# A change to a kernel

A Trainium2 kernel in Tile. Each change is traced through the code before it is run; then its result is given, and at the end why.

## The inputs

From the reference program:

~~~python
D_MODEL = 1024
BATCH = 1
SEQ = 1024
DEPTH = 1
CHUNK = 128
A_GROUPS = 8
A_WIDTH = 512
A_HEAD = A_WIDTH // A_GROUPS
B_WIDTH = 512
CONV_WIDTH = 3
C_WIDTH = 512
POOL_WINDOWS = (2, 4, 8, 16)
C_GROUP = C_WIDTH // len(POOL_WINDOWS)
IN_TOTAL = 3 * A_WIDTH + 4 * B_WIDTH + 2 * C_WIDTH + 3 * D_MODEL
RMS_EPS = 1e-6
LN_EPS = 1e-5
kernel_name = "hybrid_gmlp_shortconv_pool_gated_merge"
_first_inputs = setup_inputs
_narrow_inputs = setup_inputs
_drawn_inputs = setup_inputs
def setup_inputs(seed: int = 0) -> dict:
    key = jax.random.key(seed)
    ks = jax.random.split(key, 20)
    f32 = jnp.float32
    n = lambda k, shape: jax.random.normal(k, shape, dtype=f32)
    return {
        "x": n(ks[0], (BATCH, SEQ, D_MODEL)),
        "norm_g": 1.0 + 0.02 * n(ks[1], (DEPTH, D_MODEL)),
        "w_in": n(ks[2], (DEPTH, D_MODEL, IN_TOTAL)) * D_MODEL ** -0.5,
        "ln_g": 1.0 + 0.02 * n(ks[3], (DEPTH, A_WIDTH)),
        "ln_b": 0.02 * n(ks[4], (DEPTH, A_WIDTH)),
        "w_s": n(ks[5], (DEPTH, A_GROUPS, CHUNK, CHUNK)) * CHUNK ** -0.5,
        "b_s": 1.0 + 0.1 * n(ks[6], (DEPTH, A_GROUPS, CHUNK)),
        "conv_w": n(ks[7], (DEPTH, CONV_WIDTH, B_WIDTH)) * CONV_WIDTH ** -0.5,
        "conv_b": 0.02 * n(ks[8], (DEPTH, B_WIDTH)),
        "w_pool": n(ks[9], (DEPTH, len(POOL_WINDOWS), C_GROUP, C_GROUP)) * C_GROUP ** -0.5,
        "pool_scale": 1.0 + 0.02 * n(ks[10], (DEPTH, C_WIDTH)),
        "w_pa": n(ks[11], (DEPTH, A_WIDTH, D_MODEL)) * A_WIDTH ** -0.5,
        "w_pb": n(ks[12], (DEPTH, B_WIDTH, D_MODEL)) * B_WIDTH ** -0.5,
        "w_pc": n(ks[13], (DEPTH, C_WIDTH, D_MODEL)) * C_WIDTH ** -0.5,
        "w_o": n(ks[14], (DEPTH, D_MODEL, D_MODEL)) * D_MODEL ** -0.5,
        "final_g": 1.0 + 0.02 * n(ks[15], (D_MODEL,)),
    }
def setup_inputs(seed=0):
    import zlib
    import numpy as np
    out = dict(_first_inputs(seed))
    spreads = {}
    factors = {'norm_g': 3.328,
     'ln_g': 8.0,
     'ln_b': 8.0,
     'b_s': 2.889,
     'conv_b': 8.0,
     'pool_scale': 8.0,
     'final_g': 2.862}
    for name, (base, spread) in spreads.items():
        noise = np.random.default_rng([zlib.crc32(name.encode()), seed]).standard_normal(out[name].shape)
        drawn = base * np.exp(spread * noise) if base else spread * noise
        out[name] = __import__('jax').numpy.asarray(drawn.astype(out[name].dtype))
    for name, factor in factors.items():
        out[name] = (out[name] * factor).astype(out[name].dtype)
    return out
def setup_inputs(seed=0):
    out = dict(_narrow_inputs(seed))
    wider = {'ln_g': 11.51,
     'ln_b': 11.61,
     'b_s': 3.97,
     'conv_b': 5.62,
     'pool_scale': 5.78,
     'final_g': 3.22}
    for name, times in wider.items():
        mean = out[name].mean()
        out[name] = (mean + times * (out[name] - mean)).astype(out[name].dtype)
    return out
def setup_inputs(seed=0):
    import zlib
    import numpy as np
    out = dict(_drawn_inputs(seed))
    spreads = {}
    factors = {}
    for name, (base, spread) in spreads.items():
        noise = np.random.default_rng([zlib.crc32(name.encode()), seed]).standard_normal(out[name].shape)
        drawn = base * np.exp(spread * noise) if base else spread * noise
        out[name] = __import__('jax').numpy.asarray(drawn.astype(out[name].dtype))
    for name, factor in factors.items():
        out[name] = (out[name] * factor).astype(out[name].dtype)
    return out
~~~

## The kernel

This version passes the check below. Parts that the changes do not touch are left out, as marked.

~~~python
from contextlib import ExitStack
import concourse.bass as bass
import concourse.tile as tile
from concourse import mybir
from concourse.masks import make_identity
from concourse._compat import with_exitstack
F32 = mybir.dt.float32
F32R = mybir.dt.float32r
AF = mybir.ActivationFunctionType
ALU = mybir.AluOpType
P = 128
S = 1024
D = 1024
NT = S // P
KT = D // P
KH = KT // 2
CW = 512
CT = CW // P
HD = 64
GELU_SCALE = 1.5957691216057308
HALF = 512
RMS_EPS = 1e-6
LN_EPS = 1e-5
WINDOWS = (2, 4, 8, 16)
PAD = 16
U_V = 0
U_A = 4
U_B = 12
U_C = 28
U_G = 36
U_P = 60
U_O = 72
N_UNITS = 80
PRODUCTS = (("A11", "B11"), ("A12", "B21"), ("S2", "T2"), ("S3", "T3"),
            ("S1", "T1"), ("A22", "T4"), ("S4", "B22"))
BLOCKS = ("A11", "A12", "A22", "S1", "S2", "S3", "S4")
ORDER_N = (0, 4, 2, 3, 5, 6)
SUB_ORDER = (0, 2, 1, 3, 5, 4, 6)
SUB_BEFORE = {3: 1, 5: 2, 6: 1}
SUB_WITHIN = {0: 1, 4: 1, 2: 1}
PLAIN = 2
AHEAD = 6
RAW_AHEAD = 12
@with_exitstack
def hybrid_layer(ctx: ExitStack, tc: tile.TileContext, x, xt, units, ws, wpool, small, rows, out):
    nc = tc.nc
    const = ctx.enter_context(tc.tile_pool(name="const", bufs=1))
    big = ctx.enter_context(tc.tile_pool(name="big", bufs=1))
    dram = ctx.enter_context(tc.tile_pool(name="dram", bufs=1, space=bass.MemoryType.DRAM))
    psum = ctx.enter_context(tc.tile_pool(name="psum", bufs=8, space=bass.MemoryType.PSUM))
    BUFS = {"h": 14, "wc": 18, "raw": 4, "T": 3, "q": 6, "m": 6}
    def slot(tag, name, shape, dtype=F32):
        return big.tile(list(shape), dtype, name=name, tag=tag, bufs=BUFS[tag])
    def bank(name, shape=(P, HALF)):
        return psum.tile(list(shape), F32, name=name, tag="ps")
    def tsl(i, n=P):
        return slice(i * n, (i + 1) * n)
    def tt(eng, o, a, b, op):
        eng.tensor_tensor(out=o, in0=a, in1=b, op=op)
    def split_to(hi, lo, src, eng=None):
        nc.scalar.copy(out=hi, in_=src)
        tt(eng or nc.vector, lo, src, hi.bitcast(F32), ALU.subtract)
    def mm3(ps, wh, wl, bh, bl, first, last, shared=False):
        nc.tensor.matmul(ps, lhsT=wh, rhs=bh, start=first, stop=False, skip_group_check=shared)
        nc.tensor.matmul(ps, lhsT=wh, rhs=bl, start=False, stop=False, skip_group_check=shared)
        nc.tensor.matmul(ps, lhsT=wl, rhs=bh, start=False, stop=last, skip_group_check=shared)
    tmp = const.tile([P, 3, 3, NT], F32, name="tmp")
    mhalf = const.tile([P, NT], F32, name="mhalf")
    nc.gpsimd.memset(mhalf, -0.5)
    def rsqrt(src, scale, eps, at, dst=None):
        a, r, t = (tmp[:, at[0], e, at[1]] for e in range(3))
        nc.vector.tensor_scalar(out=a, in0=src, scalar1=scale, scalar2=eps, op0=ALU.mult, op1=ALU.add)
        tt(nc.gpsimd, r, a, mhalf[:, :a.shape[-1]], ALU.pow)
        if r.shape[-1] == 1:
            nc.vector.tensor_scalar(out=t, in0=a, scalar1=r, scalar2=r, op0=ALU.mult, op1=ALU.mult)
        else:
            tt(nc.vector, t, r, r, ALU.mult)
            tt(nc.vector, t, t, a, ALU.mult)
        nc.vector.tensor_scalar(out=t, in0=t, scalar1=-0.5, scalar2=1.5, op0=ALU.mult, op1=ALU.add)
        if dst is not None:
            if r.shape[-1] == 1:
                nc.vector.tensor_scalar(out=dst, in0=r, scalar1=t, scalar2=None, op0=ALU.mult)
            else:
                tt(nc.vector, dst, r, t, ALU.mult)
        return r, t
    def gelu(x_, t, eng):
        nc.scalar.activation(out=t, in_=x_, func=AF.Square)
        nc.vector.tensor_scalar(out=t, in0=t, scalar1=0.044715, scalar2=1.0, op0=ALU.mult, op1=ALU.add)
        tt(eng, t, t, x_, ALU.mult)
        nc.scalar.activation(out=t, in_=t, func=AF.Sigmoid, scale=GELU_SCALE)
        tt(eng, x_, x_, t, ALU.mult)
    xs, rawv, wv = {}, {}, {}
    def load_x(half, kk):
        name = f"x{half}_{kk}"
        src = xt[KH * half + kk]
        if half and kk > 1:
            xs[half, kk] = [slot("q", f"{name}_{c}", (P, HALF)) for c in range(2)]
            for c in range(2):
                nc.sync.dma_start(out=xs[half, kk][c], in_=src[:, tsl(c, HALF)])
        else:
            t = slot("m", name, (P, 2, HALF))
            nc.sync.dma_start(out=t, in_=src)
            xs[half, kk] = [t[:, c, :] for c in range(2)]
    def load_v(j):
        rawv[j] = slot("raw", f"rawv{j}", (P, 2, CW))
        nc.sync.dma_start(out=rawv[j], in_=units[U_V + j])
    sm = const.tile([P, 36], F32, name="sm")
    nc.scalar.dma_start(out=sm, in_=small)
    ng, cw, cb, psc, bs = sm[:, 0:8], sm[:, 8:20], sm[:, 20:24], sm[:, 24:28], sm[:, 28:36]
    for kk in range(KH):
        load_x(0, kk)
    for j in range(4):
        load_v(j)
    for kk in range(KH):
        load_x(1, kk)
    warm = const.tile([P, 1], F32, name="warm")
    nc.gpsimd.memset(warm, 1.0)
    nc.scalar.activation(out=warm, in_=warm, func=AF.Gelu_apprx_tanh)
    ident = const.tile([P, P], F32, name="ident")
    make_identity(nc, ident)
    ones = const.tile([P, 1], F32, name="ones")
    nc.gpsimd.memset(ones, 1.0)
    pw = bank("warm_up", (P, KH, P))
    def keep_warm(n, at=None):
        for k in range(n):
            nc.tensor.matmul(pw[:, k % KH, :], lhsT=ident if at is None else at, rhs=ident, start=True, stop=True)
    keep_warm(11)
    cinv = const.tile([P, PAD], F32, name="cinv")
    for t in range(PAD):
        nc.gpsimd.memset(cinv[:, t:t + 1], 1.0 / (t + 1))
    norms = const.tile([P, 4, NT], F32, name="norms")
    mv = const.tile([P, NT, 2], F32, name="mv")
    stats = const.tile([P, NT, 6], F32, name="stats")
    hb = {}
    for name in BLOCKS:
        hb[name] = tuple(slot("h", f"{name}{c}", (P, KH, HALF), F32R) for c in "hl")
    v_dram = dram.tile([P, NT, CW], F32, name="v_dram")
    parts, squared, row = {}, {}, {}
    def squares(half, kk):
        for c in range(2):
            sq = slot("T", f"sq{half}_{kk}_{c}", (P, HALF))
            nc.scalar.activation(out=sq, in_=xs[half, kk][c], func=AF.Square)
            if half in squared:
                tt(nc.vector, squared[half], squared[half], sq, ALU.add)
            else:
                squared[half] = sq
    def roots(half, warm=0):
        at = slice(KH * half, KH * half + KH)
        ss = bank(f"ss{half}", (P, KH))
        for i in range(KH):
            nc.tensor.matmul(ss[:, i:i + 1], lhsT=squared[half][:, tsl(i)], rhs=ones, start=True, stop=True)
        keep_warm(warm, squared[half][:, 0:P])
        rsqrt(ss, 1.0 / D, RMS_EPS, (0, at), norms[:, 1, at])
    def as_row(half, warm=0):
        row[half] = bank(f"row{half}")
        for i in range(KH):
            e = KH * half + i
            nc.tensor.transpose(out=row[half][:, tsl(i)], in_=norms[:, 1, e:e + 1].to_broadcast([P, P]), identity=ident)
        keep_warm(warm, squared[half][:, 0:P])
    def scaled(half, kk):
        for c in range(2):
            k = kk + KH * c
            o = xs[half, kk][c]
            nc.vector.scalar_tensor_tensor(out=o, in0=o, scalar=ng[:, k:k + 1], in1=row[half], op0=ALU.mult, op1=ALU.mult)
        for c in range(2):
            hi, lo = (z[:, kk, :] for z in hb[("A11", "A12", "S4", "A22")[2 * half + c]])
            split_to(hi, lo, xs[half, kk][c], nc.gpsimd if half and c else nc.vector)
            parts[half, kk + KH * c] = (hi, lo)
    def combine(kk, names):
        (f11, f12), (f21, f22) = xs[0, kk], xs[1, kk]
        for name in names:
            got = f22 if name == "S2" else bank(f"{name}_{kk}")
            a, b, op = {"S1": (f21, f22, ALU.add), "S2": (combos.get(kk), f11, ALU.subtract),
                        "S3": (f11, f21, ALU.subtract), "S4": (f12, f22, ALU.subtract)}[name]
            combos[kk] = got
            tt(nc.vector, got, a, b, op)
            hi, lo = hb[name]
            split_to(hi[:, kk, :], lo[:, kk, :], got)
    combos = {}
    def split_v(j, los):
        for c in range(2):
            k = j + KH * c
            wv[k] = (slot("wc", f"wvh{k}", (P, CW), F32R), slot("wc", f"wvl{k}", (P, CW), F32R))
            nc.scalar.copy(out=wv[k][0], in_=rawv[j][:, c, :])
            if los is not None:
                low_v(j, c, los)
    def low_v(j, c, eng):
        k = j + KH * c
        tt(eng, wv[k][1], rawv[j][:, c, :], wv[k][0].bitcast(F32), ALU.subtract)
    pv = {}
    def project_v(i, ks, first, last):
        if first:
            pv[i] = bank(f"pv{i}")
        for k in ks:
            hi, lo = parts[i // KH, k]
            mm3(pv[i], hi[:, tsl(i % KH)], lo[:, tsl(i % KH)], *wv[k], first and k == ks[0], last and k == ks[-1])
    def gelu_v(i):
        gv = slot("T", f"gv{i}", (P, CW))
        nc.scalar.activation(out=gv, in_=pv[i], func=AF.Gelu_apprx_tanh)
        nc.vector.bn_stats(out=stats[:, i, :], in_=gv)
        nc.vector.bn_aggr(out=mv[:, i, :], in_=stats[:, i, :])
        nc.sync.dma_start(out=v_dram[:, i, :], in_=gv)
    pairs = []
    for kind, j in (("g", 0), ("g", 1), ("g", 2), ("a", 0), ("g", 3), ("a", 1), ("g", 4), ("a", 2), ("g", 5), ("a", 3)):
        u = (U_G if kind == "g" else U_A) + 2 * j
        pairs.append((kind, j, (u, u + 1)))
    for j in range(4):
        pairs.append(("b", j, (U_B + 4 * j, U_B + 4 * j + 1)))
        pairs.append(("bz", j, (U_B + 4 * j + 2, U_B + 4 * j + 3)))
    for j in range(4):
        pairs.append(("c", j, (U_C + 2 * j, U_C + 2 * j + 1)))
        pairs.append(("g", 6 + j, (U_G + 12 + 2 * j, U_G + 13 + 2 * j)))
    for j in range(10, 12):
        pairs.append(("g", j, (U_G + 2 * j, U_G + 2 * j + 1)))
    steps = []
    subs = {p: list(SUB_ORDER) for p in range(PLAIN, len(pairs), 2)}
    def subs_behind(p, r):
        q = p + p % 2
        at = SUB_BEFORE if p % 2 else SUB_WITHIN
        return q, [subs[q].pop(0) for _ in range(at.get(r, 0))] if q in subs else []
    for p in range(len(pairs)):
        for r in ((0, 1) + ORDER_N[1:] if p < PLAIN else ORDER_N):
            steps.append(("n", p, r))
            q, rs = subs_behind(p, r)
            steps += [("j", q, e) for e in rs]
    NP = len(steps)
    raw, T, comb = {}, {}, {}
    def load_raw(u):
        if u not in raw:
            raw[u] = slot("raw", f"raw{u}", (P, 2, HALF))
            nc.sync.dma_start(out=raw[u], in_=units[u])
    def prep(n):
        kind, p, r = steps[n]
        name = PRODUCTS[r][1]
        u0, u1 = pairs[p][2]
        load_raw(u0)
        if kind == "n":
            load_raw(u1)
            b = {"B11": raw[u0][:, 0, :], "B21": raw[u0][:, 1, :], "B12": raw[u1][:, 0, :], "B22": raw[u1][:, 1, :]}
        else:
            v0 = pairs[p + 1][2][0]
            load_raw(v0)
            b = {"B11": raw[u0][:, 1, 0:256], "B21": raw[u0][:, 1, 256:], "B12": raw[v0][:, 1, 0:256],
                 "B22": raw[v0][:, 1, 256:]}
        def add(name, i0, i1, into=None):
            if kind == "n":
                t = bank(f"{name}_{kind}{p}")
            else:
                t = slot("T", f"{name}_{kind}{p}", (P, HALF)) if into is None else into
            if kind == "j" and into is None:
                T[kind, p, name, "rest"] = t[:, 256:]
                t = t[:, 0:256]
            tt(nc.vector if kind == "n" else nc.gpsimd, t, b[i0] if i0 in b else T[kind, p, i0], b[i1] if i1 in b else T[kind, p, i1], ALU.subtract)
            T[kind, p, name] = t
        if r == 4 and kind == "n":
            add("T1", "B12", "B11")
        elif r == 2:
            if kind == "j":
                add("T1", "B12", "B11")
            add("T2", "B22", "T1", T["j", p, "T1", "rest"] if kind == "j" else None)
        elif r == 3:
            add("T3", "B22", "B12")
        elif r == 5:
            add("T4", "B21", "T2", T["j", p, "T3", "rest"] if kind == "j" else None)
        if kind == "n":
            hi = slot("wc", f"ch{n}", (P, HALF), F32R)
            lo = slot("wc", f"cl{n}", (P, HALF), F32R)
            if name in b:
                split_to(hi, lo, b[name], nc.gpsimd)
            else:
                split_to(hi, lo, T[kind, p, name])
            comb[n] = (hi, lo)
        elif r == 0:
            hi = slot("wc", f"ch{n}", (P, HALF), F32R)
            lo = slot("wc", f"cl{n}", (P, HALF), F32R)
            split_to(hi, lo, raw[u0][:, 1, :])
            comb[n] = (hi[:, 0:256], lo[:, 0:256])
            comb[steps.index(("j", p, 1))] = (hi[:, 256:], lo[:, 256:])
        elif r > 1:
            w = slot("wc", f"cj{n}", (P, 2, 256), F32R)
            split_to(w[:, 0, :], w[:, 1, :], b[name] if name in b else T[kind, p, name])
            comb[n] = (w[:, 0, :], w[:, 1, :])
    prepped = [0]
    def ahead(n):
        while prepped[0] < min(n + AHEAD + 1, NP):
            prep(prepped[0])
            prepped[0] += 1
        m = n + RAW_AHEAD
        if m < NP:
            kind, p, _ = steps[m]
            load_raw(pairs[p][2][0])
            load_raw(pairs[p][2][1] if kind == "n" else pairs[p + 1][2][0])
    at_step = [0]
    sub = {}
    def product(want, onto=None, more=False):
        n = at_step[0]
        at_step[0] += 1
        ahead(n)
        kind, p, r = steps[n]
        assert (kind, r) == want
        wh, wl = comb.pop(n)
        ah, al = (hb if kind == "n" else sub)[PRODUCTS[r][0]]
        ps = bank(f"p{n}", (P, HALF) if kind == "n" else (P, 256)) if onto is None else onto
        nk = KH if kind == "n" else KH // 2
        for k in range(nk):
            mm3(ps, wh[:, tsl(k)], wl[:, tsl(k)], ah[:, k, :], al[:, k, :], k == 0 and onto is None,
                k == nk - 1, more or onto is not None)
        return ps
    def cut_again(first):
        hi, lo = hb["A12"]
        at = {"A11": (0, 0), "A12": (2, 0), "A21": (0, 256), "A22": (2, 256)}
        if first:
            f = {}
            for pr in (("A21", "A22"), ("A11", "A12")):
                t = slot("m", f"again_{pr[0]}", (P, 2, 2, 256))
                for e, name in enumerate(pr):
                    k0, c0 = at[name]
                    sub[name] = tuple(z[:, k0:k0 + 2, c0:c0 + 256] for z in (hi, lo))
                    f[name] = t[:, e]
                    tt(nc.vector, f[name], *(z.bitcast(F32) for z in sub[name]), ALU.add)
            for name, i0, i1, op in (("S1", "A21", "A22", ALU.add), ("S2", "S1", "A11", ALU.subtract),
                                     ("S3", "A11", "A21", ALU.subtract), ("S4", "A12", "S2", ALU.subtract)):
                f[name] = slot("q", f"again_{name}", (P, 2, 256)) if name in ("S1", "S2") else f["A21" if name == "S3" else "A12"]
                tt(nc.gpsimd, f[name], f[i0], f[i1], op)
                if name != "S4":
                    sub[name] = tuple(slot("wc", f"{name}{c}_again", (P, 2, 256), F32R) for c in "hl")
                    split_to(*sub[name], f[name])
            sub["f"] = f["S4"]
        else:
            sub["S4"] = sub["A21"]
            split_to(*sub["S4"], sub["f"])
    both, held = {}, {}
    def joint(q, r):
        lo, hi = slice(0, 256), slice(256, HALF)
        if r == 0:
            for e in range(2):
                both[q + e] = slot("q", f"p2_{q + e}", (P, HALF))
        d0, d1 = both[q], both[q + 1]
        if r == 4:
            held[q] = product(("j", r), more=True)
            tt(nc.vector, d1[:, hi], held[q], d1[:, hi], ALU.add)
        elif r == 6:
            tt(nc.vector, d1[:, lo], product(("j", r), held[q]), d1[:, lo], ALU.add)
        elif r == 0:
            nc.scalar.copy(out=d0[:, lo], in_=product(("j", r)))
        else:
            d, part = {2: (d1[:, lo], d0[:, lo]), 1: (d0[:, lo], d0[:, lo]), 3: (d1[:, hi], d1[:, lo]),
                       5: (d0[:, hi], d1[:, hi])}[r]
            tt(nc.vector, d, product(("j", r)), part, ALU.add)
    ET = mybir.EngineType
    with tc.manual_schedule(engines={ET.PE, ET.Activation, ET.DVE, ET.Pool}):
        for kk in range(KH):
            squares(0, kk)
        split_v(0, None)
        low_v(0, 0, nc.vector)
        roots(0, 5)
        low_v(0, 1, nc.gpsimd)
        as_row(0, 6)
        scaled(0, 0)
        for kk in range(1, KH):
            split_v(kk, nc.gpsimd)
            scaled(0, kk)
        for kk in range(KH):
            squares(1, kk)
        for kk in range(KH - 1):
            for c in range(2):
                for i in range(KH):
                    project_v(i, [kk + KH * c], kk == 0 and c == 0, False)
                if kk == KH - 2 and c == 0:
                    roots(1)
        as_row(1)
        for kk in range(KH):
            scaled(1, kk)
        for i in range(KH):
            project_v(i, [KH - 1, KT - 1], False, True)
            gelu_v(i)
        for i in range(KH, NT):
            combine(i - KH, ("S1", "S2", "S3"))
            project_v(i, list(range(KT)), True, True)
            if i < NT - 1:
                gelu_v(i)
            if i == NT - 2:
                prep(0)
                prepped[0] = 1
    ahead(-1)
    gelu_v(NT - 1)
    for kk in range(KH):
        combine(kk, ("S4",))
    lr = const.tile([P, NT], F32, name="lr")
    rsqrt(mv[:, :, 1], 1.0, LN_EPS, (2, slice(0, NT)), lr)
    lb = const.tile([P, NT], F32, name="lb")
    nc.vector.scalar_tensor_tensor(out=lb, in0=mv[:, :, 0], scalar=-1.0, in1=lr, op0=ALU.mult, op1=ALU.mult)
    gates = [dram.tile([P, S], F32, name=f"gate{n}") for n in range(24)]
    ys = [[dram.tile([P, S], F32, name=f"y{b}_{j}") for j in range(CT)] for b in range(3)]
    def spatial(j):
        both = slot("q", f"wsr{j}", (P, 4, P))
        wsr, lnr = both[:, 0:2, :], both[:, 2:4, :]
        nc.scalar.dma_start(out=wsr, in_=ws[:, 2 * j:2 * j + 2, :])
        nc.gpsimd.affine_select(out=wsr, in_=wsr, pattern=[[0, 2], [1, P]], compare_op=ALU.is_ge, fill=0.0,
                                base=0, channel_multiplier=-1)
        wss = slot("q", f"wss{j}", (P, 2, 2 * P), F32R)
        src = wsr.rearrange("p g t -> p (g t)")
        split_to(wss[:, 0, :], wss[:, 1, :], src, nc.gpsimd)
        for r in range(2):
            lo = r * CW + j * P
            nc.scalar.dma_start(out=lnr[:, r, :], in_=rows[0:1, lo:lo + P].broadcast_to([P, P]))
        vr = slot("m", f"vr{j}", (P, NT, P))
        nc.sync.dma_start(out=vr, in_=v_dram[:, :, tsl(j)])
        return wss, lnr, vr
    def spatial_norm(j, wss, lnr, vr):
        for i in range(NT):
            nc.scalar.activation(out=vr[:, i, :], in_=vr[:, i, :], func=AF.Identity, bias=lb[:, i:i + 1],
                                 scale=lr[:, i:i + 1])
        vh = slot("m", f"vh{j}", (P, NT, P), F32R)
        vl = slot("m", f"vl{j}", (P, NT, P), F32R)
        for half in range(2):
            c = tsl(half, KH)
            tt(nc.gpsimd, vr[:, c], vr[:, c], lnr[:, 0:1, :].to_broadcast([P, KH, P]), ALU.mult)
            tt(nc.gpsimd, vr[:, c], vr[:, c], lnr[:, 1:2, :].to_broadcast([P, KH, P]), ALU.add)
            split_to(vh[:, c], vl[:, c], vr[:, c])
        return wss, vh, vl
    def spatial_mm(j, wss, vh, vl):
        st = slot("m", f"st{j}", (P, NT, P))
        for g in range(2):
            ps = bank(f"sg{j}_{g}", (P, NT, HD))
            gc = slice(g * HD, (g + 1) * HD)
            mm3(ps, wss[:, 0, tsl(g)], wss[:, 1, tsl(g)], vh[:, :, gc], vl[:, :, gc], True, True)
            nc.scalar.activation(out=st[:, :, gc], in_=ps, func=AF.Identity, bias=bs[:, 2 * j + g:2 * j + g + 1])
        return st
# ... lines 430 to 438 left out
    def pool_weights(j):
        wr = slot("q", f"wpr{j}", (P, P))
        nc.sync.dma_start(out=wr, in_=wpool[:, j, :])
        w = slot("q", f"wp{j}", (P, 2, P), F32R)
        split_to(w[:, 0, :], w[:, 1, :], wr)
        wpt[j] = w
    def pooled(j, xc):
        win = WINDOWS[j]
        bufs = [slot("m", f"pl{j}_{e}", (P, S)) for e in range(2)]
        cur, lag, n = xc, 1, 0
        while lag < win:
            nxt = bufs[n % 2]
            nc.gpsimd.tensor_copy(out=nxt[:, :lag], in_=cur[:, :lag])
            tt(nc.vector, nxt[:, lag:], cur[:, lag:], cur[:, :S - lag], ALU.add)
            cur, lag, n = nxt, 2 * lag, n + 1
        oth = bufs[n % 2]
        e = win - 1
        nc.vector.scalar_tensor_tensor(out=oth[:, e:], in0=cur[:, e:], scalar=1.0 / win, in1=xc[:, e:],
                                       op0=ALU.mult, op1=ALU.subtract)
        tt(nc.vector, oth[:, :e], cur[:, :e], cinv[:, :e], ALU.mult)
        tt(nc.vector, oth[:, :e], oth[:, :e], xc[:, :e], ALU.subtract)
        ph = slot("m", f"ph{j}", (P, S), F32R)
        pl = slot("m", f"pw{j}", (P, S), F32R)
        split_to(ph, pl, oth)
        return ph, pl
    def pool_mm(j, ph, pl, sz):
        w = wpt[j]
        for h in range(2):
            ps = bank(f"pp{j}_{h}")
            mm3(ps, w[:, 0, :], w[:, 1, :], ph[:, tsl(h, HALF)], pl[:, tsl(h, HALF)], True, True)
            nc.vector.scalar_tensor_tensor(out=sz[:, tsl(h, HALF)], in0=ps, scalar=psc[:, j:j + 1], in1=sz[:, tsl(h, HALF)],
                                           op0=ALU.mult, op1=ALU.mult)
        nc.sync.dma_start(out=ys[2][j], in_=sz)
    lohalf, hihalf = slice(0, HALF), slice(HALF, S)
    FUNCS = {"g": (AF.Sigmoid, AF.Sigmoid), "a": (AF.Gelu_apprx_tanh, AF.Silu), "b": (None, None),
             "bz": (None, AF.Silu), "c": (None, AF.Silu)}
    conv = {}
    late = None
    sp = sp_next = None
    for p, (kind, j, _) in enumerate(pairs):
        nxt = pairs[p + 1] if p + 1 < len(pairs) else (None, None)
        f0, f1 = FUNCS[kind]
        o0 = slot("m", f"o0_{p}", (P, S))
        o1 = slot("m", f"o1_{p}", (P, S))
        def block(o, half, ps, part, func):
            dst = o[:, half]
            tt(nc.vector, dst, ps, part, ALU.add)
            if func == AF.Silu and kind != "a":
                nc.scalar.activation(out=dst, in_=dst, func=func)
            elif func == AF.Silu:
                sg = slot("q", f"sg{p}_{half.start}", (P, HALF))
                nc.scalar.activation(out=sg, in_=dst, func=AF.Sigmoid)
                tt(nc.gpsimd, dst, dst, sg, ALU.mult)
            elif func == AF.Gelu_apprx_tanh:
                gelu(dst, slot("q", f"sg{p}_{half.start}", (P, HALF)), nc.gpsimd)
            elif func:
                nc.scalar.activation(out=dst, in_=dst, func=func)
        def then(r):
            while at_step[0] < NP and steps[at_step[0]][0] == "j":
                joint(steps[at_step[0]][1], steps[at_step[0]][2])
        u2 = slot("q", f"u2_{p}", (P, HALF))
        u3 = slot("q", f"u3_{p}", (P, HALF))
        s1 = slot("q", f"s1_{p}", (P, HALF))
        px = product(("n", 0))
        nc.scalar.copy(out=s1, in_=px)
        if nxt[0] == "a":
            sp_next = spatial(nxt[1])
        then(0)
        if p < PLAIN:
            block(o0, lohalf, product(("n", 1)), s1, f0)
            if p == PLAIN - 1:
                cut_again(False)
        else:
            block(o0, lohalf, px, both[p], f0)
        py_ = product(("n", 4), more=True)
        then(4)
        if late is not None and nxt[0] is not None and not (kind == "g" and j >= 6):
            late()
            late = None
        tt(nc.vector, u2, product(("n", 2)), s1, ALU.add)
        then(2)
        tt(nc.vector, u3, product(("n", 3)), u2, ALU.add)
        block(o1, hihalf, py_, u3, f1)
        then(3)
        if p == 0:
            cut_again(True)
        block(o0, hihalf, product(("n", 5)), u3, f0)
        if kind == "g":
            nc.scalar.dma_start(out=gates[2 * j], in_=o0)
        then(5)
        if kind == "a":
# ... lines 530 to 532 left out
        sp = sp_next
        if late is not None and kind == "g" and j >= 6:
            late()
            late = None
        block(o1, lohalf, product(("n", 6), py_), u2, f1)
        then(6)
        if kind == "g":
            nc.scalar.dma_start(out=gates[2 * j + 1], in_=o1)
        elif kind == "a":
            for hs in (lohalf, hihalf):
                tt(nc.gpsimd, o0[:, hs], o0[:, hs], o1[:, hs], ALU.mult)
            late = lambda j=j, st=st, o0=o0: gate(j, st, o0)
        elif kind == "b":
            for hs in (lohalf, hihalf):
                tt(nc.gpsimd, o1[:, hs], o0[:, hs], o1[:, hs], ALU.mult)
            a = slot("m", f"a{j}", (P, S))
            nc.vector.tensor_scalar(out=a, in0=o1, scalar1=cw[:, 3 * j + 2:3 * j + 3], scalar2=cb[:, j:j + 1],
                                    op0=ALU.mult, op1=ALU.add)
            for lag in (1, 2):
                nc.vector.scalar_tensor_tensor(out=a[:, lag:], in0=o1[:, :S - lag],
                                               scalar=cw[:, 3 * j + 2 - lag:3 * j + 3 - lag],
                                               in1=a[:, lag:], op0=ALU.mult, op1=ALU.add)
            conv[j] = a
        elif kind == "bz":
            a = conv[j]
            for o in (o0, o1):
                for hs in (lohalf, hihalf):
                    tt(nc.gpsimd, a[:, hs], a[:, hs], o[:, hs], ALU.mult)
            nc.sync.dma_start(out=ys[1][j], in_=a)
# ... lines 562 to 566 left out
    ORDER = [d // 2 + KH * (d % 2) for d in range(KT)]
# ... lines 568 to 575 left out
        hi = slot("wc", f"ph{n}_", (P, HALF), F32R)
        lo = slot("wc", f"pl{n}_", (P, HALF), F32R)
# ... lines 578 to 610 left out
        def add(name, i0, i1):
            T["o", k, name] = t = slot("T", f"{name}_o{k}", (P, HALF))
            tt(nc.gpsimd, t, b[i0] if i0 in b else T["o", k, i0], b[i1] if i1 in b else T["o", k, i1], ALU.subtract)
# ... lines 614 to 620 left out
        hi, lo = right_tiles(n)
        split_to(hi, lo, b[name] if name in b else T["o", k, name])
        right[n] = (hi, lo)
    merged = {}
    left, sums = {}, {}
    PAIRS = NT // 2
    def prep_left(t, r, ks):
        name = PRODUCTS[r][0]
        if (t, r) not in left:
            left[t, r] = tuple(slot("wc", f"a{c}{t}_{r}", (P, KH, P), F32R) for c in "hl")
        def block(k, a, c):
            return merged[k][:, c, tsl(2 * t + a)]
        def add(name, k, i0, i1, op):
            if (t, name) not in sums:
                sums[t, name] = slot("T" if t else "q", f"{name}_a{t}", (P, KH, P))
            tt(nc.gpsimd, sums[t, name][:, k, :], i0, i1, op)
# ... lines 637 to 644 left out
        hi, lo = left[t, r]
# ... lines 646 to 690 left out
    nc.scalar.dma_start(out=fg, in_=rows[0:1, 1024:2048].broadcast_to([P, D]))
    def out_product(t, r, ps, ks, c0=0, c1=HALF):
        ah, al = left[t, r]
        for k in ks:
            bh, bl = right[7 * k + r]
            mm3(ps, ah[:, k, :], al[:, k, :], bh[:, c0:c1], bl[:, c0:c1], k == 0, k == KH - 1)
    res = {}
    def load_res(i):
        if i < NT:
            res[i] = slot("m", f"res{i}", (P, D))
            nc.sync.dma_start(out=res[i], in_=x[i])
    load_res(0)
    load_res(1)
    for t in range(PAIRS):
        i0, i1 = 2 * t, 2 * t + 1
        last = t == PAIRS - 1
        load_res(i1 + 2)
        ps = {}
# ... lines 709 to 714 left out
        def product_of(r):
            if t:
                ps[r] = bank(f"po{t}_{r}")
                out_product(t, r, ps[r], range(KH))
            return ps[r]
        def plus(i, c0, part):
            o = res[i][:, c0:c0 + HALF]
            tt(nc.gpsimd, o, o, part, ALU.add)
        def finish(i, q, c0, c1, psum_in, also=None):
            o, acc = res[i][:, c0:c1], norms[:, q, i:i + 1]
            tt(nc.vector, o, psum_in, o, ALU.add)
# ... lines 726 to 755 left out
        def ahead_left(r):
            if not last:
                prep_left(t + 1, r, range(KH))
        s1 = slot("q", f"os1_{t}", (P, HALF))
        u2 = slot("q", f"ou2_{t}", (P, HALF))
        u3 = slot("q", f"ou3_{t}", (P, HALF))
        nc.scalar.copy(out=s1, in_=product_of(0))
# ... lines 763 to 789 left out
_INS = ["x", "xt", "units", "ws", "wpool", "small", "rows"]
# ... lines 791 to 794 left out
    def cols(lo):
        return w[:, lo:lo + P].reshape(KT, P, P).transpose(1, 0, 2).reshape(1, P, 1024)
    parts = [w[:, 512:1024].reshape(2, KH, P, CW).transpose(1, 2, 0, 3).reshape(4, P, 1024)]
# ... lines 798 to 823 left out
def kernel(**inputs):
# ... lines 825 to 830 left out
    for name in _INS:
        a = laid[name]
        arrays[f"in_{name}_dram"] = a
        args.append(nc.dram_tensor(f"in_{name}_dram", a.shape, mybir.dt.from_np(a.dtype), kind="ExternalInput").ap())
    o = nc.dram_tensor("out_dram", (NT, P, D), F32, kind="ExternalOutput").ap()
# ... lines 836 to 840 left out
~~~

## The check

Each version is built for the chip and then run in the instruction-level simulator with its race detector on. The run must end, and the outputs must be finite and agree with the reference within bounds. A version can fail by a data race, a semaphore race, a deadlock, NaN or inf, wrong values, a read of memory that it has not written, or a refusal by the build. The simulator fills memory that was never written with NaN and refuses most reads of bytes that still belong to an earlier tile. Tile gives a tile its slot at its first write; tiles of one tag take their slots in the order in which the code first writes them, while other ready work may be reordered; a deadlock over slots is found when the kernel is built.

## Change 1, to the kernel above

~~~diff
--- before.py
+++ after.py
@@ -67,10 +67,12 @@
     tmp = const.tile([P, 3, 3, NT], F32, name="tmp")
     mhalf = const.tile([P, NT], F32, name="mhalf")
     nc.gpsimd.memset(mhalf, -0.5)
-    def rsqrt(src, scale, eps, at, dst=None):
+    def power(src, scale, eps, at):
         a, r, t = (tmp[:, at[0], e, at[1]] for e in range(3))
         nc.vector.tensor_scalar(out=a, in0=src, scalar1=scale, scalar2=eps, op0=ALU.mult, op1=ALU.add)
         tt(nc.gpsimd, r, a, mhalf[:, :a.shape[-1]], ALU.pow)
+        return a, r, t
+    def newton(a, r, t, dst):
         if r.shape[-1] == 1:
             nc.vector.tensor_scalar(out=t, in0=a, scalar1=r, scalar2=r, op0=ALU.mult, op1=ALU.mult)
         else:
@@ -83,6 +85,8 @@
             else:
                 tt(nc.vector, dst, r, t, ALU.mult)
         return r, t
+    def rsqrt(src, scale, eps, at, dst=None):
+        return newton(*power(src, scale, eps, at), dst)
     def gelu(x_, t, eng):
         nc.scalar.activation(out=t, in_=x_, func=AF.Square)
         nc.vector.tensor_scalar(out=t, in0=t, scalar1=0.044715, scalar2=1.0, op0=ALU.mult, op1=ALU.add)
@@ -109,8 +113,7 @@
     ng, cw, cb, psc, bs = sm[:, 0:8], sm[:, 8:20], sm[:, 20:24], sm[:, 24:28], sm[:, 28:36]
     for kk in range(KH):
         load_x(0, kk)
-    for j in range(4):
-        load_v(j)
+        load_v(kk)
     for kk in range(KH):
         load_x(1, kk)
     warm = const.tile([P, 1], F32, name="warm")
@@ -120,11 +123,9 @@
     make_identity(nc, ident)
     ones = const.tile([P, 1], F32, name="ones")
     nc.gpsimd.memset(ones, 1.0)
-    pw = bank("warm_up", (P, KH, P))
-    def keep_warm(n, at=None):
-        for k in range(n):
-            nc.tensor.matmul(pw[:, k % KH, :], lhsT=ident if at is None else at, rhs=ident, start=True, stop=True)
-    keep_warm(11)
+    B = [bank(f"entry{i}") for i in range(8)]
+    for k in range(11):
+        nc.tensor.matmul(B[7][:, tsl(k % KH)], lhsT=ident, rhs=ident, start=True, stop=True)
     cinv = const.tile([P, PAD], F32, name="cinv")
     for t in range(PAD):
         nc.gpsimd.memset(cinv[:, t:t + 1], 1.0 / (t + 1))
@@ -134,72 +135,78 @@
     hb = {}
     for name in BLOCKS:
         hb[name] = tuple(slot("h", f"{name}{c}", (P, KH, HALF), F32R) for c in "hl")
+    XB = ("S2", "S3", "A22", "S4")
     v_dram = dram.tile([P, NT, CW], F32, name="v_dram")
-    parts, squared, row = {}, {}, {}
+    acc, root, gvs = {}, {}, {}
+    def x_hi(half, kk):
+        for c in range(2):
+            k = kk + KH * c
+            nc.scalar.mul(out=hb[XB[2 * half + c]][0][:, kk, :], in_=xs[half, kk][c], mul=ng[:, k:k + 1])
+    def x_lo(half, kk):
+        for c in range(2):
+            k = kk + KH * c
+            hi, lo = (z[:, kk, :] for z in hb[XB[2 * half + c]])
+            nc.vector.scalar_tensor_tensor(out=lo, in0=xs[half, kk][c], scalar=ng[:, k:k + 1], in1=hi.bitcast(F32),
+                                           op0=ALU.mult, op1=ALU.subtract)
+    def w_hi(j):
+        for k in (j, j + KH):
+            wv[k] = (slot("wc", f"wvh{k}", (P, CW), F32R), slot("wc", f"wvl{k}", (P, CW), F32R))
+            nc.scalar.copy(out=wv[k][0], in_=rawv[j][:, k // KH, :])
+    def w_lo(k):
+        tt(nc.gpsimd, wv[k][1], rawv[k % KH][:, k // KH, :], wv[k][0].bitcast(F32), ALU.subtract)
     def squares(half, kk):
+        got = []
         for c in range(2):
-            sq = slot("T", f"sq{half}_{kk}_{c}", (P, HALF))
-            nc.scalar.activation(out=sq, in_=xs[half, kk][c], func=AF.Square)
-            if half in squared:
-                tt(nc.vector, squared[half], squared[half], sq, ALU.add)
+            if half not in acc:
+                acc[half] = o = slot("T", f"acc{half}", (P, HALF))
             else:
-                squared[half] = sq
-    def roots(half, warm=0):
+                o = B[4 + c]
+                got.append(o)
+            nc.scalar.activation(out=o, in_=xs[half, kk][c], func=AF.Square)
+        for o in got:
+            tt(nc.vector, acc[half], o, acc[half], ALU.add)
+    def sums(half):
         at = slice(KH * half, KH * half + KH)
-        ss = bank(f"ss{half}", (P, KH))
         for i in range(KH):
-            nc.tensor.matmul(ss[:, i:i + 1], lhsT=squared[half][:, tsl(i)], rhs=ones, start=True, stop=True)
-        keep_warm(warm, squared[half][:, 0:P])
-        rsqrt(ss, 1.0 / D, RMS_EPS, (0, at), norms[:, 1, at])
-    def as_row(half, warm=0):
-        row[half] = bank(f"row{half}")
+            nc.tensor.matmul(B[7][:, KH * half + i:KH * half + i + 1], lhsT=acc[half][:, tsl(i)], rhs=ones,
+                             start=True, stop=True)
+        root[half] = power(B[7][:, at], 1.0 / D, RMS_EPS, (0, at))
+    def roots(half):
+        newton(*root[half], norms[:, 1, KH * half:KH * half + KH])
+    def as_row(half):
         for i in range(KH):
             e = KH * half + i
-            nc.tensor.transpose(out=row[half][:, tsl(i)], in_=norms[:, 1, e:e + 1].to_broadcast([P, P]), identity=ident)
-        keep_warm(warm, squared[half][:, 0:P])
+            nc.tensor.transpose(out=B[6 + half][:, tsl(i)], in_=norms[:, 1, e:e + 1].to_broadcast([P, P]), identity=ident)
     def scaled(half, kk):
         for c in range(2):
             k = kk + KH * c
             o = xs[half, kk][c]
-            nc.vector.scalar_tensor_tensor(out=o, in0=o, scalar=ng[:, k:k + 1], in1=row[half], op0=ALU.mult, op1=ALU.mult)
-        for c in range(2):
-            hi, lo = (z[:, kk, :] for z in hb[("A11", "A12", "S4", "A22")[2 * half + c]])
-            split_to(hi, lo, xs[half, kk][c], nc.gpsimd if half and c else nc.vector)
-            parts[half, kk + KH * c] = (hi, lo)
-    def combine(kk, names):
-        (f11, f12), (f21, f22) = xs[0, kk], xs[1, kk]
+            nc.vector.scalar_tensor_tensor(out=o, in0=o, scalar=ng[:, k:k + 1], in1=B[6 + half], op0=ALU.mult, op1=ALU.mult)
+    def split_h(kk, names):
         for name in names:
-            got = f22 if name == "S2" else bank(f"{name}_{kk}")
-            a, b, op = {"S1": (f21, f22, ALU.add), "S2": (combos.get(kk), f11, ALU.subtract),
-                        "S3": (f11, f21, ALU.subtract), "S4": (f12, f22, ALU.subtract)}[name]
-            combos[kk] = got
-            tt(nc.vector, got, a, b, op)
-            hi, lo = hb[name]
-            split_to(hi[:, kk, :], lo[:, kk, :], got)
-    combos = {}
-    def split_v(j, los):
-        for c in range(2):
-            k = j + KH * c
-            wv[k] = (slot("wc", f"wvh{k}", (P, CW), F32R), slot("wc", f"wvl{k}", (P, CW), F32R))
-            nc.scalar.copy(out=wv[k][0], in_=rawv[j][:, c, :])
-            if los is not None:
-                low_v(j, c, los)
-    def low_v(j, c, eng):
-        k = j + KH * c
-        tt(eng, wv[k][1], rawv[j][:, c, :], wv[k][0].bitcast(F32), ALU.subtract)
-    pv = {}
-    def project_v(i, ks, first, last):
-        if first:
-            pv[i] = bank(f"pv{i}")
-        for k in ks:
-            hi, lo = parts[i // KH, k]
-            mm3(pv[i], hi[:, tsl(i % KH)], lo[:, tsl(i % KH)], *wv[k], first and k == ks[0], last and k == ks[-1])
+            hi, lo = (z[:, kk, :] for z in hb[name])
+            split_to(hi, lo, xs[int(name[1]) - 1, kk][int(name[2]) - 1], nc.gpsimd)
+    def split_s(name, kk, src):
+        hi, lo = (z[:, kk, :] for z in hb[name])
+        split_to(hi, lo, src)
+    pv = [B[i] for i in (0, 1, 2, 3, 4, 5, 0, 1)]
+    def project_v(i, k, terms=range(3)):
+        hi, lo = (z[:, k % KH, tsl(i % KH)] for z in hb[XB[2 * (i // KH) + k // KH]])
+        w = wv[k]
+        for e in terms:
+            nc.tensor.matmul(pv[i], lhsT=(hi, hi, lo)[e], rhs=(w[0], w[1], w[0])[e], start=k == 0 and e == 0,
+                             stop=k == KT - 1 and e == 2)
     def gelu_v(i):
-        gv = slot("T", f"gv{i}", (P, CW))
-        nc.scalar.activation(out=gv, in_=pv[i], func=AF.Gelu_apprx_tanh)
+        gvs[i] = slot("T", f"gv{i}", (P, CW))
+        nc.scalar.activation(out=gvs[i], in_=pv[i], func=AF.Gelu_apprx_tanh, scale=norms[:, 1, i:i + 1])
+        nc.sync.dma_start(out=v_dram[:, i, :], in_=gvs[i])
+    def stats_v(i, again=True):
+        gv = gvs[i]
+        if again:
+            gv = slot("T", f"gw{i}", (P, CW))
+            nc.sync.dma_start(out=gv, in_=v_dram[:, i, :])
         nc.vector.bn_stats(out=stats[:, i, :], in_=gv)
         nc.vector.bn_aggr(out=mv[:, i, :], in_=stats[:, i, :])
-        nc.sync.dma_start(out=v_dram[:, i, :], in_=gv)
     pairs = []
     for kind, j in (("g", 0), ("g", 1), ("g", 2), ("a", 0), ("g", 3), ("a", 1), ("g", 4), ("a", 2), ("g", 5), ("a", 3)):
         u = (U_G if kind == "g" else U_A) + 2 * j
@@ -218,8 +225,10 @@
         q = p + p % 2
         at = SUB_BEFORE if p % 2 else SUB_WITHIN
         return q, [subs[q].pop(0) for _ in range(at.get(r, 0))] if q in subs else []
+    for p in range(PLAIN):
+        steps += [("n", p, 0), ("n", p, 1)]
     for p in range(len(pairs)):
-        for r in ((0, 1) + ORDER_N[1:] if p < PLAIN else ORDER_N):
+        for r in ORDER_N[1:] if p < PLAIN else ORDER_N:
             steps.append(("n", p, r))
             q, rs = subs_behind(p, r)
             steps += [("j", q, e) for e in rs]
@@ -347,49 +356,158 @@
             d, part = {2: (d1[:, lo], d0[:, lo]), 1: (d0[:, lo], d0[:, lo]), 3: (d1[:, hi], d1[:, lo]),
                        5: (d0[:, hi], d1[:, hi])}[r]
             tt(nc.vector, d, product(("j", r)), part, ALU.add)
+    KORDER = [kk + KH * c for kk in range(KH) for c in range(2)]
+    first, first_s1 = {}, {}
+    def early_product(p, r):
+        n = at_step[0]
+        at_step[0] += 1
+        assert steps[n] == ("n", p, r)
+        wh, wl = comb.pop(n)
+        ah, al = hb[PRODUCTS[r][0]]
+        first[p, r] = ps = bank(f"p{n}")
+        for k in range(KH):
+            mm3(ps, wh[:, tsl(k)], wl[:, tsl(k)], ah[:, k, :], al[:, k, :], k == 0, k == KH - 1)
+    def keep_s1(p):
+        first_s1[p] = slot("q", f"s1_{p}", (P, HALF))
+        nc.scalar.copy(out=first_s1[p], in_=first[p, 0])
+    def block(p, o, half, ps, part, func, kind):
+        dst = o[:, half]
+        tt(nc.vector, dst, ps, part, ALU.add)
+        if func == AF.Silu and kind != "a":
+            nc.scalar.activation(out=dst, in_=dst, func=func)
+        elif func == AF.Silu:
+            sg = slot("q", f"sg{p}_{half.start}", (P, HALF))
+            nc.scalar.activation(out=sg, in_=dst, func=AF.Sigmoid)
+            tt(nc.gpsimd, dst, dst, sg, ALU.mult)
+        elif func == AF.Gelu_apprx_tanh:
+            gelu(dst, slot("q", f"sg{p}_{half.start}", (P, HALF)), nc.gpsimd)
+        elif func:
+            nc.scalar.activation(out=dst, in_=dst, func=func)
+    lohalf, hihalf = slice(0, HALF), slice(HALF, S)
+    outs = {}
+    def first_o0(p):
+        outs[p] = slot("m", f"o0_{p}", (P, S))
+        block(p, outs[p], lohalf, first[p, 1], first_s1[p], AF.Sigmoid, "g")
     ET = mybir.EngineType
     with tc.manual_schedule(engines={ET.PE, ET.Activation, ET.DVE, ET.Pool}):
-        for kk in range(KH):
-            squares(0, kk)
-        split_v(0, None)
-        low_v(0, 0, nc.vector)
-        roots(0, 5)
-        low_v(0, 1, nc.gpsimd)
-        as_row(0, 6)
-        scaled(0, 0)
-        for kk in range(1, KH):
-            split_v(kk, nc.gpsimd)
-            scaled(0, kk)
+        x_hi(0, 0)
+        w_hi(0)
+        x_lo(0, 0)
+        w_lo(0)
+        w_lo(4)
+        squares(0, 0)
+        x_hi(0, 1)
+        x_lo(0, 1)
+        w_hi(1)
+        w_lo(1)
+        w_lo(5)
+        squares(0, 1)
+        x_hi(0, 2)
+        x_lo(0, 2)
+        squares(0, 2)
+        squares(0, 3)
+        w_hi(2)
+        x_hi(0, 3)
+        w_hi(3)
+        w_lo(2)
+        for e in range(3):
+            for i in range(KH):
+                project_v(i, 0, [e])
+        for k in (4, 1):
+            for i in range(KH):
+                project_v(i, k)
+        for i in range(2):
+            project_v(i, 5)
+        sums(0)
+        w_lo(6)
+        w_lo(3)
+        w_lo(7)
+        x_lo(0, 3)
+        roots(0)
+        for i in range(2, KH):
+            project_v(i, 5)
+        for i in range(KH):
+            project_v(i, 2)
+        as_row(0)
         for kk in range(KH):
             squares(1, kk)
-        for kk in range(KH - 1):
-            for c in range(2):
-                for i in range(KH):
-                    project_v(i, [kk + KH * c], kk == 0 and c == 0, False)
-                if kk == KH - 2 and c == 0:
-                    roots(1)
-        as_row(1)
+        for kk in range(KH):
+            x_hi(1, kk)
+        for i in range(KH):
+            project_v(i, 6)
+        for i in range(KH):
+            project_v(i, 3)
+        sums(1)
+        for kk in range(2):
+            x_lo(1, kk)
+        roots(1)
+        for kk in range(2, KH):
+            x_lo(1, kk)
+        for i in range(KH):
+            project_v(i, 7)
+            if i == 2:
+                as_row(1)
+        prep(0)
+        for i in range(KH):
+            gelu_v(i)
+        for kk in range(KH):
+            scaled(0, kk)
+            split_h(kk, ("A11", "A12"))
+        for k in KORDER:
+            project_v(4, k)
+        gelu_v(4)
         for kk in range(KH):
             scaled(1, kk)
-        for i in range(KH):
-            project_v(i, [KH - 1, KT - 1], False, True)
-            gelu_v(i)
-        for i in range(KH, NT):
-            combine(i - KH, ("S1", "S2", "S3"))
-            project_v(i, list(range(KT)), True, True)
-            if i < NT - 1:
-                gelu_v(i)
-            if i == NT - 2:
-                prep(0)
-                prepped[0] = 1
-    ahead(-1)
-    gelu_v(NT - 1)
-    for kk in range(KH):
-        combine(kk, ("S4",))
+        for k in KORDER:
+            project_v(5, k)
+        gelu_v(5)
+        for i in range(6, NT):
+            for k in KORDER:
+                project_v(i, k)
+        f11, f12 = ([xs[0, kk][c] for kk in range(KH)] for c in range(2))
+        f21, f22 = ([xs[1, kk][c] for kk in range(KH)] for c in range(2))
+        for kk in range(KH):
+            s1_, s2_ = (B[6 + c - 2 * (kk % 2)] for c in range(2))
+            tt(nc.vector, s1_, f21[kk], f22[kk], ALU.add)
+            tt(nc.vector, s2_, s1_, f11[kk], ALU.subtract)
+            tt(nc.vector, f12[kk], f12[kk], s2_, ALU.subtract)
+            split_s("S1", kk, s1_)
+            split_s("S2", kk, s2_)
+            if kk == 1:
+                gelu_v(6)
+        for n in range(1, 4):
+            prep(n)
+        gelu_v(7)
+        early_product(0, 0)
+        early_product(0, 1)
+        early_product(1, 0)
+        early_product(1, 1)
+        prep(4)
+        for kk in range(KH):
+            split_h(kk, ("A22",))
+        prep(5)
+        split_s("S4", 0, f12[0])
+        keep_s1(0)
+        for kk in range(1, KH):
+            split_s("S4", kk, f12[kk])
+        at = [B[6 + kk % 2] for kk in range(KH)]
+        for kk in range(KH):
+            tt(nc.vector, at[kk], f11[kk], f21[kk], ALU.subtract)
+            if kk:
+                split_s("S3", kk - 1, at[kk - 1])
+            else:
+                first_o0(0)
+        split_s("S3", 3, at[3])
+        keep_s1(1)
+        for n in range(6, 9):
+            prep(n)
+        first_o0(1)
+    prepped[0] = 9
     lr = const.tile([P, NT], F32, name="lr")
-    rsqrt(mv[:, :, 1], 1.0, LN_EPS, (2, slice(0, NT)), lr)
     lb = const.tile([P, NT], F32, name="lb")
-    nc.vector.scalar_tensor_tensor(out=lb, in0=mv[:, :, 0], scalar=-1.0, in1=lr, op0=ALU.mult, op1=ALU.mult)
+    def v_norm():
+        rsqrt(mv[:, :, 1], 1.0, LN_EPS, (2, slice(0, NT)), lr)
+        nc.vector.scalar_tensor_tensor(out=lb, in0=mv[:, :, 0], scalar=-1.0, in1=lr, op0=ALU.mult, op1=ALU.mult)
     gates = [dram.tile([P, S], F32, name=f"gate{n}") for n in range(24)]
     ys = [[dram.tile([P, S], F32, name=f"y{b}_{j}") for j in range(CT)] for b in range(3)]
     def spatial(j):
@@ -469,7 +587,6 @@
             nc.vector.scalar_tensor_tensor(out=sz[:, tsl(h, HALF)], in0=ps, scalar=psc[:, j:j + 1], in1=sz[:, tsl(h, HALF)],
                                            op0=ALU.mult, op1=ALU.mult)
         nc.sync.dma_start(out=ys[2][j], in_=sz)
-    lohalf, hihalf = slice(0, HALF), slice(HALF, S)
     FUNCS = {"g": (AF.Sigmoid, AF.Sigmoid), "a": (AF.Gelu_apprx_tanh, AF.Silu), "b": (None, None),
              "bz": (None, AF.Silu), "c": (None, AF.Silu)}
     conv = {}
@@ -478,51 +595,41 @@
     for p, (kind, j, _) in enumerate(pairs):
         nxt = pairs[p + 1] if p + 1 < len(pairs) else (None, None)
         f0, f1 = FUNCS[kind]
-        o0 = slot("m", f"o0_{p}", (P, S))
+        o0 = slot("m", f"o0_{p}", (P, S)) if p >= PLAIN else outs[p]
         o1 = slot("m", f"o1_{p}", (P, S))
-        def block(o, half, ps, part, func):
-            dst = o[:, half]
-            tt(nc.vector, dst, ps, part, ALU.add)
-            if func == AF.Silu and kind != "a":
-                nc.scalar.activation(out=dst, in_=dst, func=func)
-            elif func == AF.Silu:
-                sg = slot("q", f"sg{p}_{half.start}", (P, HALF))
-                nc.scalar.activation(out=sg, in_=dst, func=AF.Sigmoid)
-                tt(nc.gpsimd, dst, dst, sg, ALU.mult)
-            elif func == AF.Gelu_apprx_tanh:
-                gelu(dst, slot("q", f"sg{p}_{half.start}", (P, HALF)), nc.gpsimd)
-            elif func:
-                nc.scalar.activation(out=dst, in_=dst, func=func)
         def then(r):
             while at_step[0] < NP and steps[at_step[0]][0] == "j":
                 joint(steps[at_step[0]][1], steps[at_step[0]][2])
         u2 = slot("q", f"u2_{p}", (P, HALF))
         u3 = slot("q", f"u3_{p}", (P, HALF))
-        s1 = slot("q", f"s1_{p}", (P, HALF))
-        px = product(("n", 0))
-        nc.scalar.copy(out=s1, in_=px)
+        if p < PLAIN:
+            s1 = first_s1[p]
+        else:
+            s1 = slot("q", f"s1_{p}", (P, HALF))
+            px = product(("n", 0))
+            nc.scalar.copy(out=s1, in_=px)
         if nxt[0] == "a":
             sp_next = spatial(nxt[1])
         then(0)
-        if p < PLAIN:
-            block(o0, lohalf, product(("n", 1)), s1, f0)
-            if p == PLAIN - 1:
-                cut_again(False)
-        else:
-            block(o0, lohalf, px, both[p], f0)
+        if p >= PLAIN:
+            block(p, o0, lohalf, px, both[p], f0, kind)
         py_ = product(("n", 4), more=True)
         then(4)
+        if p == 0:
+            for i in (5, 6, 7):
+                stats_v(i, False)
         if late is not None and nxt[0] is not None and not (kind == "g" and j >= 6):
             late()
             late = None
         tt(nc.vector, u2, product(("n", 2)), s1, ALU.add)
         then(2)
         tt(nc.vector, u3, product(("n", 3)), u2, ALU.add)
-        block(o1, hihalf, py_, u3, f1)
+        block(p, o1, hihalf, py_, u3, f1, kind)
         then(3)
         if p == 0:
             cut_again(True)
-        block(o0, hihalf, product(("n", 5)), u3, f0)
+            cut_again(False)
+        block(p, o0, hihalf, product(("n", 5)), u3, f0, kind)
         if kind == "g":
             nc.scalar.dma_start(out=gates[2 * j], in_=o0)
         then(5)
@@ -534,8 +641,13 @@
         if late is not None and kind == "g" and j >= 6:
             late()
             late = None
-        block(o1, lohalf, product(("n", 6), py_), u2, f1)
+        block(p, o1, lohalf, product(("n", 6), py_), u2, f1, kind)
         then(6)
+        if p == 0:
+            for i in range(5):
+                stats_v(i)
+        elif p == 1:
+            v_norm()
         if kind == "g":
             nc.scalar.dma_start(out=gates[2 * j + 1], in_=o1)
         elif kind == "a":
~~~

### Trace

1. The diff, hunk by hunk.
 - `rsqrt` is split into `power` and `newton`, on `tmp` as before.
 - `load_v(kk)` is interleaved with `load_x(0, kk)`; tags `m` and `raw`.
 - Eight `ps` tiles `B[0..7]` replace `pw`, `ss`, `row`, `pv` and the combination banks.
 - `x_hi`/`x_lo` write unnormalised `x*ng` into the `S2,S3,A22,S4` tiles. `gelu_v` applies the norm as `scale`. `stats_v` is split off and reloads `gw` on tag `T`.
 - `steps` now begins (n,0,0),(n,0,1),(n,1,0),(n,1,1).
 - The entry schedule is rewritten with `early_product`, `keep_s1`, `first_o0`, and `prepped[0] = 9`.
 - `v_norm` becomes a function called at p=1.
 - The main loop drops products 0 and 1 for p<2, and `cut_again(False)` moves to p=0.

2. `newton(*power(...), dst)`: are the operands the same? `power` returns a, r, t in the order that `newton` takes. Half 0 uses `tmp[:,0,e,0:4]` and half 1 uses 4:8, so the two open roots do not overlap. `roots(half)` writes `norms[:,1,at]` before `as_row(half)` and `gelu_v` in the code. Closed.

3. Loads. `m` has 6 slots: x0_0..x0_3, x1_0, x1_1. `q` holds the four halves of x1_2 and x1_3. `raw` holds rawv0..3. The order changes, the set does not.

4. Does every projection operand have a writer? k=0,4: `x_hi(0,0)`, `w_hi(0)`, `x_lo(0,0)`, `w_lo(0)`, `w_lo(4)`. k=1,5: the same with index 1. k=2: `x_hi/x_lo(0,2)`, `w_hi(2)`, `w_lo(2)`. k=6: `w_lo(6)` precedes it. k=3,7: `x_lo(0,3)`, `w_lo(3)`, `w_lo(7)` precede `project_v(i, 3)`. For i>=4, `x_lo(1,kk)` for kk 0..3 all come before `project_v(4, k)`. All are written first.

5. Accumulation flags. For i<4 the k order is 0,4,1,5,2,6,3,7, and `KORDER` is the same. `start=k == 0 and e == 0` fires once on the first matmul and `stop` on the last. Each group has a bank to itself (0..3, then 4, 5, 0, 1), so the Trainium skill's PSUM rule that a start clears the whole bank's bits harms no other open group. pv[6]=B[0] starts after `gelu_v(0)` has read it.

6. Do the squares in B[4], B[5] survive? kk=0: c=0 writes `acc`, c=1 writes B[5], then acc += B[5]. Later kk: both banks are added. Pools of readers: the vector engine takes one PSUM input and one SBUF input, which is legal. `project_v(4)` starts B[4] with start=True after both halves. Closed.

7. B[7]: warm-up, then `sums(0)` in columns 0..3, `sums(1)` in 4..7, then the row from `as_row(1)`. Each sum is a one-matmul group; clearing bits leaves the data. `power` reads its columns before the row overwrites them, a write after read on a tile that the dependency tracking covers. B[6] holds row 0 until `scaled(0, 3)`.

8. Is the mathematics kept? Token i·128+p lies on PSUM partition p, so `scale=norms[:, 1, i:i+1]` normalises after the product; the skill's "ScalarE: Activation LUTs" gives func(scale·in+bias), with scale allowed per partition. `x_lo` forms x·ng − hi in fp32, matching `x_hi`. `nc.scalar.mul` gets a [P,1] operand, which that engine's scale permits. Squares read xs before `scaled` rewrites it.

9. Combinations: S1=f21+f22, S2=S1−f11, f12 becomes A12−S2=S4, S3=f11−f21. A12 was split by `split_h(0..)` before f12 changes, and f22 stays intact for A22. The tiles S2, S3, A22 and S4 are rewritten only after `project_v(7)`. GpSimd in `split_h` sees only SBUF; PSUM sources go through `split_s` on the vector engine.

10. PSUM slots. The eight B tiles hold everything until their last accesses. Last uses: B[0] `gelu_v(6)`, B[1] `gelu_v(7)`, B[2], B[3] their gelus, B[4], B[5] the kk=3 splits. All precede `early_product(0, 0)`, giving six free. p0..p3, T1 (prep 4) and T2 (prep 5) take six; B[6], B[7] serve S3. prep(6) needs T3: p0 went with `keep_s1(0)`, p1 with `first_o0(0)`, and T1 after T2 and its split. prep(7)'s T4 also fits. No cycle.

11. `wc`, 18 slots: 16 weights plus prep(0)'s two give 18. prep(1) follows `project_v(7)` in the code, so weights are freeing. Preps 0..8 take 18 even with none freed. `cut_again(True)` comes after step 6 with preps to 12: steps 7..12 take 12, the S1,S2,S3 tiles six, total 18. prep(13) waits on product 7, which needs nothing from prep(13).

12. `m` slots for `first_o0(0)`: f11[0] and f21[0] are last read by the kk=0 S3 subtract just before, and f12[0] by `split_s("S4", 0, ...)`. x0_0 is free. For o0_1 others are free. Later o0_0, o0_1, o1_0 and two again tiles make five, o1_1 six.

13. `q`: x1_2, x1_3 (four) plus s1_0, s1_1 is six, exactly full. At p=0 after step 6: s1_1, u2_0, u3_0 and the two again sums make five. At p=1 s1_1, u2_1, u3_1, p2_2, p2_3 make five.

14. `T`, 3 slots: acc0, acc1, gv0..gv7. gv0..gv4 free on their store to `v_dram`. gv5..gv7 fill all three until `stats_v(i, False)` after product (n,4). Does a T write come sooner? Step 14 (j,2,2) is the first j prep that takes T, made by `ahead(8)`, later. Then T1_j2 holds one slot and gw0..gw4 rotate in two. T3_j2 is prep(17), at p=1. `gw` reads `v_dram`, already written.

15. Could the `gw` loads stall behind raw loads? `ahead(6)` asks for a fifth raw tile, freed at prep(16). That code lies outside the manual block, where ready work may be reordered. All `mv` columns are written before `v_norm` at p=1; the first norm use is at p=2.

16. Steps and assertions: index 4..8 are r=4,2,3,5,6 of p=0; 9.. are p=1's 4,2,3, then j at 12. The loop asks for 4,2,3,5,6 in turn, and `then(3)` at p=1 takes j r=0. `comb` for (j,2,1) is placed by index. Matches.

17. `cut_again(False)` overwrites the A21 quarter of hb["A12"] at p=0. Its readers are `early_product(0,1)`, `early_product(1,1)` and the adds into f, all earlier; r=1 is never issued again for "n". First sub use is step 12. The later `sums = {}` rebinds only after the last call of `sums`. Left-out bodies such as gate and finish cannot be examined.

18. Weighing: no fault was found. The riskiest access is the reuse of B[4..7] beside the early product banks, closed by the last reads in `split_s` and `keep_s1(0)`. The tight `q` and `wc` counts leave some doubt. The forecast is a pass.

Verdict before the run: it passes the check (chance of passing: 82 in 100).

### Result

The version passed the check. It also gave the right result on a Trainium2 chip.

## Why change 1 passed

A near version deadlocked:

~~~text
DeadlockException: Deadlock detected!
Tile raw40_786 (needed by I-787, InstDMACopy from kernel.py::240) is waiting for a slot of tag 'raw' of pool 'big' (bufs=4); all of that tag's slots are held by raw36_385, raw37_387, raw38_580, raw39_582.
Tile o0_0_671 (needed by I-672, InstTensorTensor from kernel.py::59) is waiting for a slot of tag 'm' of pool 'big' (bufs=6); all of that tag's slots are held by x0_0_71, x0_1_75, x0_2_79, x0_3_83, x1_0_87, x1_1_89.
If the tiles on a line above must be live at the same time, raise bufs= for their tag or give some of them another tag.
  line 947, in kernel: with tile.TileContext(nc, schedule_with_timeline_sim=True) as tc:
~~~

From that version to this one:

~~~diff
--- before.py
+++ after.py
@@ -476,5 +476,4 @@
             if kk == 1:
                 gelu_v(6)
-        prep(4)
         for n in range(1, 4):
             prep(n)
@@ -484,4 +483,5 @@
         early_product(1, 0)
         early_product(1, 1)
+        prep(4)
         for kk in range(KH):
             split_h(kk, ("A22",))
@@ -491,5 +491,4 @@
         for kk in range(1, KH):
             split_s("S4", kk, f12[kk])
-        first_o0(0)
         at = [B[6 + kk % 2] for kk in range(KH)]
         for kk in range(KH):
@@ -497,4 +496,6 @@
             if kk:
                 split_s("S3", kk - 1, at[kk - 1])
+            else:
+                first_o0(0)
         split_s("S3", 3, at[3])
         keep_s1(1)
~~~

The tightest place is the first write of `o0_0`. It needs a slot of tag `m`, whose six slots still hold x0_0 to x0_3, x1_0 and x1_1. `first_o0(0)` writes it with a vector-engine add inside `tc.manual_schedule`, which lists `ET.DVE`. The code's order is therefore the engine's order there, likely, judging by the code and the deadlock.

Here that add follows `tt(nc.vector, at[kk], f11[kk], f21[kk], ALU.subtract)` for kk=0. This subtract is the last read of f11[0]. The other half of x0_0, f12[0], was last read by `split_s("S4", 0, f12[0])`. So x0_0 is finished with before `o0_0` asks for a slot.

In the near version `first_o0(0)` stood before the loop. No `m` tile could then end: every one still had its f11 or f21 half to be read by a subtract queued behind the waiting add. The message names `o0_0_671` and exactly those six holders. The diff also moves `prep(4)`, which takes slots of `ps` and `wc`; the message names neither tag.

The line for raw40 is likely a consequence. raw36 and raw37 are last read by preps 7 and 8, and these stand behind the same add.

The deciding rule, that a tile takes its slot at its first write and that a cycle over slots is found when the kernel is built, comes from the check's text and the message. The near version gave no program, so no chip run of it exists.

The trace in hindsight. The forecast was right. Step 12 decided it: it names the kk=0 subtract and the S4 split as the last reads of x0_0 before `first_o0(0)`. Step 18 then ranked the reuse of B[4..7] as the riskiest access, while the near version broke on tag `m`.

Step 15 is false in at least these two places. "`ahead(6)` asks for a fifth raw tile": `ahead(5)` does so first, since 5+12 is step 17, a "j" step of pair 2, which loads raw40 and raw4. "freed at prep(16)": raw36 is last read in prep(7) and raw37 in prep(8), both inside the manual block.

The first norm use at p=2 in step 15 rests on left-out lines. The pass settles the doubts about the `q` and `wc` counts for this build.

To carry over. When output work is moved into a manually ordered block, check for each new tile's first write into a full tag that some tile of that tag can have its last read without that write; where that read is on the same engine, it must stand earlier in that engine's order, not merely somewhere nearby.
